# A change to a kernel

A Trainium2 kernel in raw Bass. Each change is traced through the code before it is run; then its result is given, and at the end why.

## The inputs

From the reference program:

~~~python
D_MODEL = 1024
BATCH = 1
SEQ = 512
DEPTH = 2
N_A_LAYERS = DEPTH // 2
N_B_LAYERS = DEPTH - N_A_LAYERS
HEAD_DIM = 64
SB_HEADS = D_MODEL // HEAD_DIM
NSA_HEADS = D_MODEL // HEAD_DIM
NSA_KV_GROUPS = 4
NSA_HPG = NSA_HEADS // NSA_KV_GROUPS
CMP_LEN = 32
CMP_STRIDE = 16
CMP_HIDDEN = 256
SEL_LEN = 64
SEL_TOPK = 16
WINDOW = 512
D_FF = 4 * D_MODEL
ROPE_THETA = 500000.0
ROT_DIM = HEAD_DIM // 4
Q_BLOCK = 128
NORM_EPS = 1e-5
NEG = -1e30
FORCED_SCORE = 1e6
DEPTH_2 = 1
MIX_WIDTH = D_MODEL
SWA_Q_HEADS = 8
SWA_KV_HEADS = 2
SWA_GROUP = SWA_Q_HEADS // SWA_KV_HEADS
WINDOW_2 = 128
BLOCK = 128
DIFF_HEADS = 4
DIFF_VDIM = 2 * HEAD_DIM
SWA_Q_COLS = SWA_Q_HEADS * HEAD_DIM
SWA_KV_COLS = SWA_KV_HEADS * HEAD_DIM
DIFF_QK_COLS = DIFF_HEADS * 2 * HEAD_DIM
DIFF_V_COLS = DIFF_HEADS * DIFF_VDIM
IN_COLS = SWA_Q_COLS + 2 * SWA_KV_COLS + 2 * DIFF_QK_COLS + DIFF_V_COLS
SWA_OUT = SWA_Q_HEADS * HEAD_DIM
DIFF_OUT = DIFF_HEADS * DIFF_VDIM
MEM_LEN = 256
CROSS_HEADS = 4
def setup_inputs(seed=0):
    out = dict(first_inputs(seed))
    for name, value in second_inputs(seed + 1).items():
        if name != "x":
            out[name + "_2"] = value
    return out
def setup_inputs(seed=0):
    import zlib
    import numpy as np
    out = dict(_drawn_inputs(seed))
    spreads = {}
    factors = {'kv_norm': 8.0,
     'nsa_gate_b': 4.53,
     'g_mix_2': 4.641,
     'sinks_2': 8.0,
     'lambda_q1_2': 6.379,
     'lambda_k1_2': 4.569,
     'lambda_k2_2': 4.039,
     'g_diff_2': 5.433,
     'g_cross_2': 8.0,
     'g_mem_2': 8.0,
     'g_mlp_2': 10.011,
     'g_final_2': 8.33}
    for name, (base, spread) in spreads.items():
        noise = np.random.default_rng([zlib.crc32(name.encode()), seed]).standard_normal(out[name].shape)
        drawn = base * np.exp(spread * noise) if base else spread * noise
        out[name] = __import__('jax').numpy.asarray(drawn.astype(out[name].dtype))
    for name, factor in factors.items():
        out[name] = (out[name] * factor).astype(out[name].dtype)
    return out
~~~

## The kernel

This version passes the check below. Parts that the changes do not touch are left out, as marked.

~~~python
import concourse.bass as bass
from concourse import mybir
from concourse.alu_op_type import AluOpType as ALU
from contextlib import ExitStack
import numpy as np
F32 = mybir.dt.float32
F32R = mybir.dt.float32r
I32 = mybir.dt.int32
ACT = mybir.ActivationFunctionType
AXL = mybir.AxisListType
P = 128
S = 512
D = 1024
KT = D // P
QT = S // P
MEM = 256
HD = 64
BLK = 256
CH = 4
NCMP = 31
NCP = 32
EPS = 1e-5
NEG = -1e30
BIG = 3e38
# ... lines 25 to 43 left out
def build_program(nc, dram, out):
    b = FIRST
    with ExitStack() as ctx:
        base = [(nc.sbuf_base + 63) // 64 * 64]
        def place(name, shape, dt=F32, at=None):
# ... lines 49 to 56 left out
        KB = 1024
        x = place("x_res", [P, KT, S])
        HOFF = base[0]
# ... lines 60 to 65 left out
        o_hi = place("o_hi", [P, KT, S], F32R)
        o_lo = place("o_lo", [P, KT, S], F32R)
        AOFF = base[0]
# ... lines 69 to 72 left out
        XOFF = base[0]
# ... lines 74 to 84 left out
        ident = place("ident", [P, P])
# ... lines 86 to 98 left out
        gdiff = place("gdiff", [P, 1])
# ... lines 100 to 139 left out
        od = place("od", [P, 4, S], at=AOFF + 40 * KB)
        f_probs = place("f_probs", [P, 4, 2, 5 * P], at=HOFF)
        f_probsT = place("f_probsT", [P, 2, 2, S], at=HOFF + 20 * KB)
        d_sq = place("d_sq", [P, S], at=XOFF)
        f_min, f_nm, f_sink, f_sum, f_rcp = (place("f_" + n, [P, 4, 2, 2], at=XOFF + (4 + i) * KB)
                                             for i, n in enumerate(("min", "nm", "sink", "sum", "rcp")))
        d_sum = place("d_sum", [P, 4, QT], at=XOFF + 9 * KB)
# ... lines 147 to 154 left out
        ps = ctx.enter_context(nc.psum_tensor("ps", [P, 8, S], F32))
# ... lines 156 to 183 left out
        f_s, f_mx, f_low, f_bias, f_snk, f_p, f_den, f_rc, f_scaled, f_a, f_t, f_c0, f_c1, f_pv, f_hi, f_lo = (sem("f_" + n) for n in (
            "s", "mx", "low", "bias", "snk", "p", "den", "rc", "scaled", "a", "t", "c0", "c1", "pv", "hi", "lo"))
        d_od, d_squared, d_summed, d_std, d_rstd, d_scaled, d_turned, d_hi, d_lo = (sem("d_" + n) for n in (
            "od", "squared", "summed", "std", "rstd", "scaled", "turned", "hi", "lo"))
        def wait(eng, s, value):
            if not isinstance(value, int) or value > 0:
                eng.wait_ge(s, value)
        def f32(ap):
            return ap.bitcast(F32)
# ... lines 193 to 216 left out
        def scalar_tile(act, name, t, squares=True, splits=True):
# ... lines 218 to 224 left out
            for src, n, g, hi, lo in k["splits"] if splits else []:
                act.activation(hi[:, t, 0:n], src[:, t, :], ACT.Copy, scale=g[:, t:t + 1]).then_inc(hhi_ready, 1)
            m = len(k["squares"])
            for p, (src, n, g, into) in enumerate(k["squares"] if squares else []):
                if t > 0:
                    wait(act, acc_ready, k["a0"] + m * (t - 1) + p)
                act.activation((into if t == 0 else sq)[:, 0:n], src[:, t, :], ACT.Square,
                               scale=1.0 if g is None else g[:, t:t + 1]).then_inc(sq_ready, 1)
        def vector_tile(dve, name, t, squares=True, splits=True):
            k = NORMS[name]
            m = len(k["splits"])
            for p, (src, n, g, hi, lo) in enumerate(k["splits"] if splits else []):
                dve.wait_ge(hhi_ready, k["h0"] + m * t + p + 1)
                dve.scalar_tensor_tensor(out=lo[:, t, 0:n], in0=src[:, t, :], scalar=g[:, t:t + 1], in1=f32(hi[:, t, 0:n]),
                                         op0=ALU.mult, op1=ALU.subtract).then_inc(h_ready, 1)
            m = len(k["squares"])
            for p, (src, n, g, into) in enumerate(k["squares"] if squares else []):
                dve.wait_ge(sq_ready, k["s0"] + m * t + p + 1)
                if t > 0:
                    wait(dve, acc_ready, k["a0"] + m * (t - 1) + p)
                    dve.tensor_tensor(into[:, 0:n], into[:, 0:n], sq[:, 0:n], ALU.add).then_inc(acc_ready, 1)
            if k["parts"] == "double" and t == KT - 1:
                dve.wait_ge(acc_ready, k["a1"] - 1)
                dve.scalar_tensor_tensor(out=acc2, in0=acc, scalar=EPS, in1=acc2, op0=ALU.mult, op1=ALU.add).then_inc(acc_ready, 1)
        def tensor_root(pe, name):
            k = NORMS[name]
            wait(pe, std_ready, k["i"])
# ... lines 252 to 282 left out
        def vector_root(dve, name):
# ... lines 284 to 295 left out
            dve.reciprocal(rstd[:, :], rstd[:, :]).then_inc(rstd_ready, 1)
# ... lines 297 to 301 left out
        def scalar_resplit(act):
            act.wait_ge(tile_done, 2 * b["cmp"])
            for t in range(KT):
                act.activation(h_hi[:, t, :], x[:, t, :], ACT.Copy, scale=g_of("mix1")[:, t:t + 1]).then_inc(rhi_ready, 1)
        def vector_resplit(dve):
            for t in range(KT):
                dve.wait_ge(rhi_ready, t + 1)
                dve.scalar_tensor_tensor(out=h_lo[:, t, :], in0=x[:, t, :], scalar=g_of("mix1")[:, t:t + 1],
                                         in1=f32(h_hi[:, t, :]), op0=ALU.mult, op1=ALU.subtract).then_inc(r_ready, 1)
# ... lines 311 to 322 left out
        def scalar_split(act, blk, par, half):
            act.wait_ge(raw_landed[par], 16 * half + 16)
            wait(act, tile_done, 2 * blk - 2)
            act.activation(w_hi[:, par, :, :], w_raw[:, par, :, :], ACT.Copy).then_inc(hi_ready, 1)
        def vector_split(dve, blk, par):
            dve.wait_ge(hi_ready, blk + 1)
            dve.tensor_tensor(w_lo[:, par, :, :], w_raw[:, par, :, :], f32(w_hi[:, par, :, :]), ALU.subtract).then_inc(split_ready, 1)
# ... lines 330 to 337 left out
        def three(pe, o, l_hi, l_lo, r_hi, r_lo, first, last):
            pe.matmul(o, l_hi, r_hi, start=first, stop=False)
            pe.matmul(o, l_hi, r_lo, start=False, stop=False)
            return pe.matmul(o, l_lo, r_hi, start=False, stop=last)
        def tensor_block_T(pe, blk, par, r_hi, r_lo, n, ready=None, tiles=(0, 1), root=None, order=tuple(range(KT)), last=None):
            pe.wait_ge(split_ready, blk + 1)
            for j in tiles:
                pe.wait_ge(tile_free, 2 * blk + j + 1)
# ... lines 346 to 352 stand in the diff
                               r_hi[:, k, 0:n], r_lo[:, k, 0:n], k == order[0], k == order[-1])
                mm.then_inc(tile_done, 1)
                if root is not None and j == 0:
                    tensor_root(pe, root)
        def tensor_block_N(pe, blk, par, plan):
            a_hi, a_lo = (m_hi, m_lo) if plan is MEMORY else (h_hi, h_lo)
            pe.wait_ge(split_ready, blk + 1)
            for j, parts in plan:
# ... lines 361 to 369 left out
        VALUES_A = [(1, [(t, P, P, t * P) for t in range(QT)])]
        def ready(name, split=0):
            return (h_ready, NORMS[name]["h0"] + split, len(NORMS[name]["splits"]))
        def run_between(eng, between, i, u):
            if between is not None and isinstance(i, int) and 2 * i + u in between:
                between[2 * i + u](eng)
        def tensor_linear_T(pe, first, n, r_hi, r_lo, tokens=S, ready=None, root=None, between=None, order=tuple(range(KT)), last=None):
            def step(i, u):
                head = isinstance(i, int) and i + u == 0
                rooted = isinstance(i, int) and 2 * i + u == (1 if root == "mix0" else 0)
                tensor_block_T(pe, first + 2 * i + u, (first + u) % 2, r_hi, r_lo, tokens, ready if head else None,
                               root=root if rooted else None, order=order, last=last if head else None)
                run_between(pe, between, i, u)
            block_steps(pe, n, step, ahead=max(between) // 2 + 1 if between else 1 if ready else 0)
# ... lines 384 to 388 left out
        def scalar_linear(act, first, n, root=None, between=None):
            def step(i, u):
                next_split(act, "scalar", first, i, u)
                if root is not None and isinstance(i, int) and i + u == 0:
# ... lines 393 to 411 left out
        def vector_residual(dve, name):
            first = NORMS[name]["first"]
            for q in range(4):
                next_split(dve, "vector", first, 0, q)
                for j in (0, 1):
                    t = 2 * q + j
                    dve.wait_ge(tile_done, 2 * first + t + 1)
                    dve.tensor_tensor(x[:, t, :], ps[:, 2 * ((first + q) % 2) + j, :], x[:, t, :], ALU.add).then_inc(tile_free, 1)
# ... lines 420 to 445 left out
        def scalar_mlp(act, m, name, following):
            first = b["mlp%d" % m]
            def body(c):
                for q in range(8):
# ... lines 450 to 454 left out
                    for j in (0, 1):
                        t = 2 * q + j
                        n = 8 * (CH * m + c) + t
                        if q < 4:
# ... lines 459 to 461 left out
                            act.activation(o_hi[:, t, :], hid_buf[:, t % 2, :], ACT.Copy).then_inc(hid_hi, 1)
# ... lines 463 to 465 left out
        def vector_mlp(dve, m, name, following):
            first = b["mlp%d" % m]
            def body(c):
                for q in range(8):
# ... lines 470 to 474 left out
                    for j in (0, 1):
                        bank = ps[:, 2 * ((first + q) % 2) + j, :]
                        dve.wait_ge(tile_done, 2 * blk + j + 1)
                        if q >= 4:
                            t = 2 * (q - 4) + j
                            dve.tensor_tensor(x[:, t, :], bank, x[:, t, :], ALU.add).then_inc(tile_free, 1)
# ... lines 481 to 490 left out
                        dve.tensor_tensor(o_lo[:, t, :], hid_buf[:, t % 2, :], f32(o_hi[:, t, :]), ALU.subtract).then_inc(hid_ready, 1)
# ... lines 492 to 563 left out
        def scalar_sb(act):
            def beta(k):
                wait(act, k_a, 2 * (k - 1))
                for i in (0, 1):
                    t, at, w = segment(k, i)
                    act.wait_ge(k_s, 2 * k + i + 1)
                    act.activation(left[:, k % 2, :, at:at + w], ps[:, 2 * i:2 * i + 2, 0:w], ACT.Sigmoid,
                                   scale=-HD ** -0.5).then_inc(k_left, 1)
            def copy(k):
                act.wait_ge(k_t, k + 1)
                wait(act, k_pv, k - 1)
                act.activation(stickT[:, k % 2, :, :].rearrange("p a b -> p (a b)"), flat[:, 4 * S:4 * S + 10 * P],
                               ACT.Copy).then_inc(k_c, 1)
            def high(k):
                if k % 2:
                    act.wait_ge(k_pv, k + 1)
                    act.activation(o_hi[:, k // 2, :], ps[:, 7, :], ACT.Copy).then_inc(k_hi, 1)
# ... lines 581 to 587 left out
        def vector_sb(dve):
# ... lines 589 to 593 left out
            def low(k):
                if k % 2:
                    dve.wait_ge(k_hi, k // 2 + 1)
                    dve.tensor_tensor(o_lo[:, k // 2, :], ps[:, 7, :], f32(o_hi[:, k // 2, :]), ALU.subtract).then_inc(k_lo, 1)
# ... lines 598 to 603 left out
        def pool_sb(pool):
# ... lines 605 to 613 left out
            for a in (0, 1):
                for i in (0, 1):
                    t, at, w = segment(a, i)
                    ins = pool.memset(stick[:, a, :, at + w - 1:at + w], 0.0)
            for k in range(STEPS):
                pool.wait_ge(k_scan, k + 1)
                wait(pool, k_t, k - 1)
                for i in (0, 1):
                    t, at, w = segment(k, i)
                    pool.tensor_tensor(stick[:, k % 2, :, at:at + w - 1], left[:, k % 2, :, at + 1:at + w],
                                       left[:, k % 2, :, at:at + w - 1], ALU.subtract).then_inc(k_a, 1)
# ... lines 625 to 647 left out
        for name, its, scale in [("cross", 2, MEM ** -0.5)]:
# ... lines 649 to 660 left out
        def tensor_attention(pe, name):
            a = ATT[name]
            U = a["units"]
            def scores(it, v):
                ahead = len(a["direct"])
                in_place = isinstance(it, int) and it < ahead
                wait(pe, mx_ready, unit_no(a, it, v))
# ... lines 668 to 670 left out
            def turn(it, v):
                pe.wait_ge(pn_ready, unit_no(a, it, v) + 1)
                wait(pe, pt_copied, unit_no(a, it, v))
# ... lines 674 to 676 left out
            def values(it, v):
                pe.wait_ge(pt_copied, unit_no(a, it, v) + 1)
                if U[v]["opens"]:
                    wait(pe, olo_done, output_no(a, it, v))
# ... lines 681 to 686 left out
        def scalar_attention(act, name):
            a = ATT[name]
            U = a["units"]
            def copy(it, v):
# ... lines 691 to 693 left out
                wait(act, pv_done, n - 1)
                act.activation(probsT[0:rows, U[v]["par"], 0:width], pt[0:rows, 0:width], ACT.Copy).then_inc(pt_copied, 1)
            def expo(it, v):
# ... lines 697 to 699 left out
                for t, at, w, mask in U[v]["regions"]:
                    ins = act.activation(probs[:, par, at:at + w], probs[:, par, at:at + w], ACT.Exp,
                                         bias=stat_nm[:, par, t:t + 1], accum_out=stat_sum[:, par, t:t + 1])
                ins.then_inc(p_ready, 1)
            def high(it, v):
# ... lines 705 to 708 left out
                for mt in range(2):
                    ins = act.activation(o_hi[:, 4 * it + 2 * v + mt, :], ps[:, 6 + mt, :], ACT.Copy)
                ins.then_inc(ohi_done, 1)
            pipelined(act, a["its"], len(U), [(2, copy), (0, expo), (3, high)], ahead=len(a["direct"]))
        def vector_attention(dve, name):
            a = ATT[name]
            U = a["units"]
            def largest(it, v):
# ... lines 717 to 719 left out
                wait(dve, t_done, n - 1)
                dve.sem_inc(begun)
                for t, at, w, mask in U[v]["regions"]:
                    dve.tensor_scalar(probs[:, par, at:at + w], sc[:, at:at + w], a["scale"], None, ALU.mult)
                    ins = dve.tensor_reduce(stat_max[:, par, t:t + 1], sc[:, at:at + w], AXL.X, ALU.max)
                ins.then_inc(mx_ready, 1)
                dve.wait_ge(mx_ready, n + 1)
                dve.tensor_scalar(stat_nm[:, par, :], stat_max[:, par, :], -a["scale"], None, ALU.mult).then_inc(nm_ready, 1)
            def normal(it, v):
# ... lines 729 to 731 left out
                dve.reciprocal(stat_rc[:, par, :], stat_sum[:, par, :]).then_inc(rc_ready, 1)
                dve.wait_ge(rc_ready, n + 1)
                for t, at, w, mask in U[v]["regions"]:
                    ins = dve.tensor_scalar(probs[:, par, at:at + w], probs[:, par, at:at + w], stat_rc[:, par, t:t + 1], None, ALU.mult)
                ins.then_inc(pn_ready, 1)
            def low(it, v):
                if not U[v]["closes"]:
                    return
                r = U[v]["rows"]
                dve.wait_ge(ohi_done, output_no(a, it, v) + 1)
                for mt in range(2):
                    t = 4 * it + 2 * v + mt
                    ins = dve.tensor_tensor(o_lo[:, t, :], ps[:, 6 + mt, :], f32(o_hi[:, t, :]), ALU.subtract)
# ... lines 745 to 751 stand in the diff
            if n < ND:
                t, at, w = segment(n, i)
                return t, at, 0, w
            return SWA_SEGMENTS[n % 2][i]
        def blocks(n):
            return BLOCKS[n % 2] if n < ND else SWA_BLOCKS[n % 2]
        def block_at(n, j, t):
            i = [part(n, i)[0] for i in (0, 1)].index(t)
            return part(n, i)[1] + P * j - part(n, i)[2]
        def diff_rows(c):
            return slice(HD * c, HD * c + HD)
        def tensor_mixed(pe):
# ... lines 764 to 773 stand in the diff
                            q, k = inp[r, 4 + n // 2, P * t:P * t + P], inp[r, 8 + n // 2, 0:w]
                        else:
                            p = n // 2 - 4
                            q, k = inp[r, p, P * t:P * t + P], ka_dup[r, p // 2, k0:k0 + w]
                        mm = pe.matmul(ps[:, 2 * i + e, 0:w], q, k, start=True, stop=True)
                    mm.then_inc(f_s, 1)
            def turn(n):
                if n < ND:
                    pe.wait_ge(f_a, n + 1)
                else:
                    pe.wait_ge(f_scaled, n + 1)
                wait(pe, f_c0, n)
                wait(pe, f_c1, n - ND)
                for e in (0,) if n < ND else (0, 1):
                    for m, (j, t) in enumerate(blocks(n)):
                        at = block_at(n, j, t)
                        mm = pe.transpose(flat[:, (4 + e) * S + P * m:(4 + e) * S + P * m + P], f_probs[:, n % 4, e, at:at + P],
                                          ident[:, :])
                mm.then_inc(f_t, 1)
            def values(n):
                pe.wait_ge(f_c0, n + 1)
                turned = f_probsT[:, n % 2, :, :].rearrange("p a b -> p (a b)")
                if n < ND:
                    h = n // 2
                    if n % 2 == 0:
                        wait(pe, d_od, h - 1)
# ... lines 800 to 802 left out
                else:
                    p = n // 2 - 4
                    pe.wait_ge(f_c1, n - ND + 1)
                    if n % 2 == 0 and p < 2:
                        pe.wait_ge(d_od, 3 + p)
                    if n % 2 == 0 and p >= 2:
                        pe.wait_ge(f_lo, p - 1)
                    for m, (j, t) in enumerate(blocks(n)):
                        for e in (0, 1):
                            mm = pe.matmul(ps[HD * e:HD * e + HD, 6 + p % 2, P * t:P * t + P],
# ... lines 813 to 834 stand in the diff
            def second():
                turn(NF - 2)
                values(NF - 3)
            def third():
                turn(NF - 1)
                values(NF - 2)
            return {6: second, 0: third, 3: lambda: values(NF - 1)}
        def scalar_mixed(act):
            def expo(n):
                act.wait_ge(f_mx, 2 * n + 2)
                bias = f_min
                if n >= ND:
                    act.wait_ge(f_bias, n - ND + 1)
                    act.activation(f_sink[:, n % 4, :, :], f_sink[:, n % 4, :, :], ACT.Exp).then_inc(f_snk, 1)
                    bias = f_nm
                for i in (0, 1):
                    t, at, k0, w = part(n, i)
                    for e in (0, 1):
                        ins = act.activation(f_probs[:, n % 4, e, at:at + w], f_probs[:, n % 4, e, at:at + w], ACT.Exp, scale=-1.0,
                                             bias=bias[:, n % 4, e, i:i + 1], accum_out=f_sum[:, n % 4, e, i:i + 1])
                ins.then_inc(f_p, 1)
            def copy(n):
                act.wait_ge(f_t, n + 1)
                wait(act, f_pv, n - 1)
                w = P * len(blocks(n))
                act.activation(f_probsT[:, n % 2, :, :].rearrange("p a b -> p (a b)")[:, 0:w], flat[:, 4 * S:4 * S + w],
                               ACT.Copy).then_inc(f_c0, 1)
            def high(n):
                if n >= ND and n % 2:
                    p = n // 2 - 4
                    act.wait_ge(f_pv, n + 1)
                    act.activation(o_hi[:, p, :], ps[:, 6 + p % 2, :], ACT.Copy).then_inc(f_hi, 1)
# ... lines 867 to 887 stand in the diff
                for i in (0, 1):
                    t, at, k0, w = part(n, i)
                    dve.wait_ge(f_s, 2 * n + i + 1)
                    mask = m_causal[:, S - w:S] if n < ND else m_swa[:, 2 * P - w:2 * P]
                    for e in (0, 1):
                        ins = dve.tensor_tensor_reduce(f_probs[:, n % 4, e, at:at + w], ps[:, 2 * i + e, 0:w], mask, -HD ** -0.5, BIG,
                                                       ALU.add, ALU.min, f_min[:, n % 4, e, i:i + 1])
                    ins.then_inc(f_mx, 1)
                if n >= ND:
                    p = n // 2 - 4
                    both = lambda ap: ap[:, 2 * p:2 * p + 2].unsqueeze(2).broadcast_to([P, 2, 2])
                    dve.wait_ge(f_mx, 2 * n + 2)
                    dve.tensor_tensor(f_nm[:, n % 4, :, :], f_min[:, n % 4, :, :], both(nsink), ALU.min).then_inc(f_low, 1)
                    dve.wait_ge(f_low, n - ND + 1)
                    dve.tensor_tensor(f_sink[:, n % 4, :, :], f_nm[:, n % 4, :, :], both(sinks), ALU.add).then_inc(f_bias, 1)
            def inverse(n):
                dve.wait_ge(f_p, n + 1)
                if n >= ND:
                    dve.wait_ge(f_snk, n - ND + 1)
                    dve.tensor_tensor(f_sum[:, n % 4, :, :], f_sum[:, n % 4, :, :], f_sink[:, n % 4, :, :], ALU.add).then_inc(f_den, 1)
                    dve.wait_ge(f_den, n - ND + 1)
                dve.reciprocal(f_rcp[:, n % 4, :, :], f_sum[:, n % 4, :, :]).then_inc(f_rc, 1)
            def combine(n):
                if n >= ND:
                    return
                dve.wait_ge(f_scaled, n + 1)
                for i in (0, 1):
                    t, at, k0, w = part(n, i)
                    ins = dve.scalar_tensor_tensor(out=f_probs[:, n % 4, 0, at:at + w], in0=f_probs[:, n % 4, 0, at:at + w],
                                                   scalar=f_rcp[:, n % 4, 0, i:i + 1], in1=f_probs[:, n % 4, 1, at:at + w],
                                                   op0=ALU.mult, op1=ALU.add)
                ins.then_inc(f_a, 1)
            def copy(n):
                if n < ND:
                    return
                dve.wait_ge(f_t, n + 1)
                wait(dve, f_pv, n - 1)
                w = P * len(blocks(n))
                dve.tensor_copy(f_probsT[:, n % 2, 1, 0:w], ps[:, 5, 0:w]).then_inc(f_c1, 1)
            def output(n):
                if n % 2 == 0:
                    return
                if n < ND:
# ... lines 931 to 975 stand in the diff
                for i in (0, 1):
                    t, at, k0, w = part(n, i)
                    if n < ND:
                        ins = pool.tensor_scalar(f_probs[:, n % 4, 1, at:at + w], f_probs[:, n % 4, 1, at:at + w],
                                                 f_rcp[:, n % 4, 1, i:i + 1], neglam[:, 0:1], ALU.mult, ALU.mult)
                        continue
                    for e in (0, 1):
# ... lines 983 to 989 stand in the diff
                    pool.tensor_tensor(d_sq[:, :], od[:, h, :], od[:, h, :], ALU.mult).then_inc(d_squared, 1)
        cs_max, cs_sum, cs_gate, cs_fac = (sem("cs_" + n) for n in ("max", "sum", "gate", "fac"))
        begun = sem("begun")
        GROUPS = 4
        NSA = []
        for g in range(GROUPS):
            NSA.append((g, None, 0, 0))
            NSA += [(g, 2 * g + i, t, br) for i in (0, 1) for t in range(QT) for br in (0, 1)]
# ... lines 998 to 1001 left out
        def n_heads(n):
            return sum(NSA[m][1] is not None for m in range(n))
        def tensor_nsa(pe):
            def scores(n):
                g, p, t, br = NSA[n]
                slot = 2 * (n % 2)
                wait(pe, n_mx, n - 1)
                if p is None:
                    for t in range(QT):
                        for half in (0, 1):
                            for e in (0, 1):
                                r = slice(HD * e, HD * e + HD)
# ... lines 1014 to 1016 left out
                else:
                    w = P * (t + 1)
                    for e in (0, 1):
                        r = slice(HD * e, HD * e + HD)
# ... lines 1021 to 1023 left out
            def turn(n):
                g, p, t, br = NSA[n]
                pe.wait_ge(n_pn, n + 1)
                if p is None:
                    wait(pe, n_c[0], n)
                    for t in range(QT):
                        mm = pe.transpose(ps[:, 4, P * t:P * t + P], pcmp[:, P * t:P * t + P], ident[:, :])
                    mm.then_inc(n_t[0], 1)
                    return
                for e in (0, 1):
                    wait(pe, n_c[e], (n, n_heads(n))[e])
# ... lines 1035 to 1037 left out
            def values(n):
# ... lines 1039 to 1041 left out
                if t + br == 0:
                    wait(pe, n_olo, p - 1)
# ... lines 1044 to 1073 left out
        def scalar_nsa(act):
            def expo(n):
                g, p, t, br = NSA[n]
                if p is None:
                    act.wait_ge(n_nm, g + 1)
                    act.activation(pcmp[:, :], pcmp[:, :], ACT.Exp, scale=HD ** -0.5).then_inc(n_p, 1)
# ... lines 1080 to 1082 left out
                for e in (0, 1):
                    ins = act.activation(n_probs[:, n % 4, e, 0:w], n_probs[:, n % 4, e, 0:w], ACT.Exp, scale=-1.0,
                                         bias=n_min[:, n % 4, e:e + 1], accum_out=n_sum[:, n % 4, e:e + 1])
                ins.then_inc(n_p, 1)
            def copy(n):
                g, p, t, br = NSA[n]
                act.wait_ge(n_t[0], n + 1)
                if p is None:
                    wait(act, n_pv, n_heads(CMP_AT[g - 1]) if g > 1 else 0)
                    act.activation(cmpT[:, g % 2, :], ps[:, 4, :], ACT.Copy).then_inc(n_c[0], 1)
                    return
                wait(act, n_pv, n_heads(n) - 1)
                w = P * (t + 1)
                act.activation(n_probsT[:, n % 2, 0, 0:w], ps[:, 4, 0:w], ACT.Copy).then_inc(n_c[0], 1)
            def high(n):
                p = NSA[n][1]
                if p is not None and LAST_OF[p] == n:
                    act.wait_ge(n_pv, n_heads(n) + 1)
                    act.activation(o_hi[:, p, :], ps[:, 6 + p % 2, :], ACT.Copy).then_inc(n_ohi, 1)
# ... lines 1102 to 1111 left out
        def vector_nsa(dve):
            def largest(n):
# ... lines 1114 to 1116 left out
                if p is None:
                    wait(dve, n_t[0], CMP_AT[g - 1] + 1 if g else 0)
                    for e in (0, 1):
                        s = ps[:, slot + e, 0:8 * NCP].rearrange("p (t h n) -> p t h n", t=QT, h=2)
                        d = pcmp[:, :].rearrange("p (t h o n) -> p t h o n", t=QT, h=2, o=2)[:, :, :, e, :]
                        ins = dve.tensor_tensor(d, s, m_cmp[:, :, :].unsqueeze(2).broadcast_to([P, QT, 2, NCP]), ALU.add)
                    ins.then_inc(n_mx, 1)
                    dve.wait_ge(n_mx, n + 1)
                    dve.tensor_reduce(cstat[:, 0, :], rows_of(pcmp[:, :]), AXL.X, ALU.max).then_inc(cs_max, 1)
                    dve.wait_ge(cs_max, g + 1)
                    dve.tensor_tensor(rows_of(pcmp[:, :]), rows_of(pcmp[:, :]), over_rows(0), ALU.subtract).then_inc(n_nm, 1)
                    return
                w = P * (t + 1)
                if n >= 4:
                    wait(dve, n_t[0], n - 3)
                    wait(dve, n_t[1], n_heads(n - 3))
                for e in (0, 1):
                    ins = dve.tensor_tensor_reduce(n_probs[:, n % 4, e, 0:w], ps[:, slot + e, 0:w], m_causal[:, S - w:S],
                                                   -HD ** -0.5, BIG, ALU.add, ALU.min, n_min[:, n % 4, e:e + 1])
                ins.then_inc(n_mx, 1)
            def inverse(n):
                g, p, t, br = NSA[n]
                dve.wait_ge(n_p, n + 1)
                if p is None:
                    dve.tensor_reduce(cstat[:, 1, :], rows_of(pcmp[:, :]), AXL.X, ALU.add).then_inc(cs_sum, 1)
                    dve.tensor_tensor(cmp4(cstat[:, 2, :]), gates[:, :, 4 * g:4 * g + 4],
                                      anyv[:, :].unsqueeze(2).broadcast_to([P, QT, 4]), ALU.mult).then_inc(cs_gate, 1)
                    dve.wait_ge(cs_sum, 2 * g + 1)
                    dve.reciprocal(cstat[:, 1, :], cstat[:, 1, :]).then_inc(cs_sum, 1)
# ... lines 1146 to 1149 left out
                dve.reciprocal(n_rcp[:, n % 4, :], n_sum[:, n % 4, :]).then_inc(n_rc, 1)
            def copy(n):
# ... lines 1152 to 1156 left out
                wait(dve, n_pv, k - 1)
# ... lines 1158 to 1173 left out
        def pool_nsa(pool):
            pool.wait_ge(g_ready, 1)
            for n in range(NU):
# ... lines 1177 to 1182 left out
                for e in (0, 1):
                    c = 16 * (br + 1) + 2 * p + e
                    ins = pool.tensor_scalar(n_probs[:, n % 4, e, 0:w], n_probs[:, n % 4, e, 0:w], n_rcp[:, n % 4, e:e + 1],
# ... lines 1186 to 1312 left out
        def vector_turned(dve):
# ... lines 1314 to 1316 left out
            for m in range(2):
                four = ps[:, 6, TC * (2 + m):TC * (3 + m)].rearrange("p (g n) -> p g n", g=4).unsqueeze(2).broadcast_to([P, 4, 4, NCMP])
                ins = dve.tensor_copy(cval[:, m, :, :, 0:NCMP], four)
            ins.then_inc(cgel, 1)
        def vector_compressed(dve):
            dve.wait_ge(ccmp, 1)
            dve.tensor_copy(k_cmp[:, :, 0:NCMP], ps[:, 7, 0:TC].rearrange("p (g n) -> p g n", g=4)).then_inc(ccmp_done, 1)
            dve.tensor_copy(v_cmp[:, :, :], ps[:, 6, 0:4 * HD].rearrange("p (g n) -> p g n", g=4)).then_inc(ccmp_done, 1)
        def vector_trig(dve, table):
            done = [10 * table]
            def link(ins):
                done[0] += 1
                ins.then_inc(trig_v, 1)
# ... lines 1330 to 1355 left out
        def vector_consts(dve):
# ... lines 1357 to 1362 left out
            dve.tensor_tensor(lams[:, 4:5], lams[:, 3:4], lams[:, 2:3], ALU.subtract).then_inc(lam_s, 1)
            dve.wait_ge(lam_s, 3)
            dve.tensor_scalar(neglam[:, :], lams[:, 4:5], -LAM_INIT, None, ALU.add).then_inc(lam_s, 1)
            dve.tensor_scalar(nsink[:, :], sinks[:, :], -1.0, None, ALU.mult).then_inc(lam_s, 1)
            dve.tensor_scalar(gdiff[:, :], gdiff[:, :], 1.0 - LAM_INIT, None, ALU.mult).then_inc(lam_s, 1)
# ... lines 1368 to 1373 left out
        def vector_gates(dve):
# ... lines 1375 to 1382 left out
            dve.tensor_tensor(gates[:, :, :], turned, gb, ALU.add).then_inc(tile_free, 1)
# ... lines 1384 to 1386 left out
            dve.tensor_scalar(gates[:, :, :], gates[:, :, :], 1.0, None, ALU.add).then_inc(gsum, 1)
            dve.wait_ge(gsum, 2)
            dve.reciprocal(gates[:, :, :], gates[:, :, :]).then_inc(g_ready, 1)
# ... lines 1390 to 1411 left out
        def _(pool):
# ... lines 1413 to 1420 left out
            for k in range(2):
                for half in range(2):
                    pool.dma_start(ka_dup[HD * half:HD * half + HD, k, :], inp[HD * k:HD * k + HD, 12, :]).then_inc(dup_a, 16)
            pool_mixed(pool)
            pool.wait_ge(f_pv, NF)
            pool.wait_ge(d_turned, 2)
            pool.dma_start(mem[:, :, :], dram["memT"]).then_inc(mem_landed, 16)
        @block.tensor
        def _(pe):
# ... lines 1430 to 1432 left out
            last = tensor_sb(pe)
# ... lines 1434 to 1442 left out
            def turn_queries(pair, then=None):
                def run(pe):
                    pe.wait_ge(tile_free, 4 + 2 * (b["q"] + pair + 1))
                    tensor_rope(pe, 4 + 2 * pair, 2)
                    if then is not None:
                        then(pe)
                return run
            tensor_linear_T(pe, b["q"], 4, h_hi, h_lo, ready=(r_ready, 0, 1), between={
# ... lines 1451 to 1455 left out
            for t in range(QT):
                mm = pe.transpose(ps[:, 2 * par + 1, P * t:P * t + P], gates_T[:, P * t:P * t + P], ident[:, :])
# ... lines 1458 to 1462 left out
            last = tensor_nsa(pe)
            tensor_linear_T(pe, b["nsa_o"], 4, o_hi, o_lo, ready=(n_olo, 0, 1), last=last)
# ... lines 1465 to 1470 left out
            tensor_linear_T(pe, b["in"], 6, h_hi, h_lo, ready=ready("mix2"), root="mix2", between={
                3: turn_tiles(0, 2, 3), 4: turn_tiles(2, 3, 4), 5: turn_tiles(5, 3, 5)})
            blk = b["in"] + 6
            tensor_block_T(pe, blk, blk % 2, h_hi, h_lo, S, tiles=(0,))
            tensor_block_N(pe, blk, blk % 2, VALUES_A)
            turn_tiles(8, 2, 6)(pe)
            tensor_block_N(pe, blk + 1, (blk + 1) % 2, WHOLE)
            turn_tiles(10, 3, 7)(pe)
            tensor_block_N(pe, blk + 2, blk % 2, WHOLE)
            pe.wait_ge(tile_free, 4 + 2 * b["out"])
# ... lines 1481 to 1488 stand in the diff
            pe.wait_ge(tile_free, 4 + 2 * b["co"])
            last = tensor_attention(pe, "cross")
            tensor_linear_T(pe, b["co"], 4, o_hi, o_lo, ready=lambda k: (olo_done, ATT["cross"]["o0"] + k // 2 + 1), last={6: last})
            tensor_mlp(pe, 2, "mlp2")
            tensor_root(pe, "final2")
        @block.scalar
        def _(act):
            for name, t in FIRST_CONSTS:
# ... lines 1497 to 1638 left out
def layout(i):
# ... lines 1640 to 1657 left out
    d = dict(
# ... lines 1659 to 1663 left out
        gdiff=np.ascontiguousarray(i["g_diff_2"][0][:, None]), positions=rows(i["positions_2"][0]))
# ... lines 1665 to 1677 left out
~~~

## The check

Each version is built for the chip and then run in the instruction-level simulator with its race detector on. The run must end, and the outputs must be finite and agree with the reference within bounds. A version can fail by a data race, a semaphore race, a deadlock, NaN or inf, wrong values, a read of memory that it has not written, or a refusal by the build. The simulator fills memory that was never written with NaN and refuses most reads of bytes that still belong to an earlier tile.

## Change 1, to the kernel above

~~~diff
--- before.py
+++ after.py
@@ -346,7 +346,7 @@
                 for k in order:
                     if last is not None and j == 0 and k in last:
                         last[k]()
-                    if ready is not None and j == 0 and (order[0] == 0 or k < order[0]):
+                    if ready is not None and j == 0:
                         wait(pe, *(ready(k) if callable(ready) else (ready[0], ready[1] + ready[2] * k + 1)))
                     w = slice(j * P, j * P + P)
                     mm = three(pe, ps[:, 2 * par + j, 0:n], w_hi[:, par, k, w], w_lo[:, par, k, w],
@@ -745,7 +745,9 @@
                 ins.then_inc(olo_done, 1)
             pipelined(dve, a["its"], len(U), [(1, normal), (0, largest), (3, low)], ahead=len(a["direct"]))
         ND, NF = 8, 16
-        TURN_AT = 14
+        HALF = S // 2
+        turned_diff = lambda h: ps[:, 2 * (h % 2):2 * (h % 2) + 2, HALF:S]
+        halves = lambda ap: ap.rearrange("p (a b) -> p a b", a=2)
         SWA_SEGMENTS = (((0, 0, 0, P), (1, P, 0, 2 * P)), ((2, 0, P, 2 * P), (3, 2 * P, 2 * P, 2 * P)))
         SWA_BLOCKS = (((0, 0), (0, 1), (1, 1)), ((1, 2), (2, 2), (2, 3), (3, 3)))
         def part(n, i):
@@ -764,10 +766,7 @@
             def scores(n):
                 for i in (0, 1):
                     t, at, k0, w = part(n, i)
-                    if n == TURN_AT:
-                        pe.wait_ge(d_lo, 2 * i + 2)
-                    else:
-                        wait(pe, f_mx, 2 * (n - 1) + i + 1)
+                    wait(pe, f_mx, 2 * (n - 1) + i + 1)
                     for e in (0, 1):
                         r = diff_rows(e)
                         if n < ND:
@@ -813,22 +812,21 @@
                                            va[:, j, HD * (p // 2):HD * (p // 2) + HD], turned[:, S * e + P * m:S * e + P * m + P],
                                            start=(n % 2 == 0 and m == 0), stop=(n % 2 == 1 and m == 3))
                 mm.then_inc(f_pv, 1)
-            def turn_diff():
-                for i in (0, 1):
-                    pe.wait_ge(f_mx, 2 * TURN_AT - 1 + i)
-                    for h in (2 * i, 2 * i + 1):
-                        pe.wait_ge(d_scaled, h + 1)
-                        for t in range(QT):
-                            mm = pe.transpose(ps[:, h, P * t:P * t + P], od[:, h, P * t:P * t + P], ident[:, :])
-                    mm.then_inc(d_turned, 1)
+            def turn_diff(i):
+                for h in (2 * i, 2 * i + 1):
+                    pe.wait_ge(d_scaled, h + 1)
+                    wait(pe, d_lo, h - 1)
+                    for t in range(QT):
+                        mm = pe.transpose(turned_diff(h)[:, t // 2, P * (t % 2):P * (t % 2) + P], od[:, h, P * t:P * t + P], ident[:, :])
+                mm.then_inc(d_turned, 1)
             for m in range(NF):
-                if m == TURN_AT:
-                    turn_diff()
                 scores(m)
                 if m >= 3:
                     turn(m - 3)
                 if m >= 4:
                     values(m - 4)
+                if m >= NF - 2:
+                    turn_diff(m - NF + 2)
             turn(NF - 3)
             values(NF - 4)
             pe.wait_ge(f_mx, 2 * NF)
@@ -867,21 +865,21 @@
             def root():
                 act.wait_ge(d_summed, 4)
                 act.activation(d_sum[:, :, :], d_sum[:, :, :], ACT.Sqrt, bias=eps_c[:, 0:1], scale=1.0 / P).then_inc(d_std, 1)
-            def high_diff():
-                for h in range(4):
-                    act.wait_ge(d_turned, h // 2 + 1)
-                    act.activation(o_hi[:, 4 + h, :], ps[:, h, :], ACT.Copy, scale=gdiff[:, 0:1]).then_inc(d_hi, 1)
+            def high_diff(i):
+                for h in (2 * i, 2 * i + 1):
+                    act.wait_ge(d_turned, i + 1)
+                    act.activation(halves(o_hi[:, 4 + h, :]), turned_diff(h), ACT.Copy, scale=gdiff[:, 0:1]).then_inc(d_hi, 1)
             for m in range(NF + 5):
-                if m == TURN_AT:
-                    high_diff()
                 if 1 <= m < NF + 1:
                     expo(m - 1)
-                if m == TURN_AT - 1:
+                if m == 12:
                     root()
                 if 3 <= m < NF + 3:
                     copy(m - 3)
                 if 4 <= m < NF + 4:
                     high(m - 4)
+                if NF - 1 <= m <= NF:
+                    high_diff(m - NF + 1)
         def vector_mixed(dve):
             def largest(n):
                 wait(dve, f_t, n - 3)
@@ -931,45 +929,52 @@
                     h = n // 2
                     dve.wait_ge(f_pv, n + 1)
                     dve.tensor_copy(od[:, h, :], ps[:, 6 + h % 2, :]).then_inc(d_od, 1)
+                    if h == 3:
+                        dve.wait_ge(d_od, 4)
+                        for t in range(QT):
+                            tile = od[:, h, P * t:P * t + P]
+                            ins = dve.tensor_tensor_reduce(d_sq[:, P * t:P * t + P], tile, tile, 1.0, 0.0, ALU.mult, ALU.add,
+                                                           d_sum[:, h, t:t + 1])
+                        ins.then_inc(d_summed, 1)
                     return
                 p = n // 2 - 4
                 dve.wait_ge(f_hi, p + 1)
                 dve.tensor_tensor(o_lo[:, p, :], ps[:, 6 + p % 2, :], f32(o_hi[:, p, :]), ALU.subtract).then_inc(f_lo, 1)
-            def sums(n):
-                if n < ND and n % 2:
-                    dve.wait_ge(d_squared, n // 2 + 1)
-                    dve.tensor_reduce(d_sum[:, n // 2, :], d_sq[:, :].rearrange("p (a b) -> p a b", a=QT), AXL.X,
-                                      ALU.add).then_inc(d_summed, 1)
-            def scale_diff():
-                dve.wait_ge(d_std, 1)
-                dve.reciprocal(d_sum[:, :, :], d_sum[:, :, :]).then_inc(d_rstd, 1)
-                dve.wait_ge(d_rstd, 1)
-                for h in range(4):
+            def sums(h):
+                dve.wait_ge(d_squared, h + 1)
+                dve.tensor_reduce(d_sum[:, h, :], d_sq[:, :].rearrange("p (a b) -> p a b", a=QT), AXL.X,
+                                  ALU.add).then_inc(d_summed, 1)
+            def scale_diff(i):
+                if i == 0:
+                    dve.wait_ge(d_std, 1)
+                    dve.reciprocal(d_sum[:, :, :], d_sum[:, :, :]).then_inc(d_rstd, 1)
+                    dve.wait_ge(d_rstd, 1)
+                for h in (2 * i, 2 * i + 1):
                     tiles = od[:, h, :].rearrange("p (a b) -> p a b", a=QT)
                     dve.tensor_tensor(tiles, tiles, d_sum[:, h, :].unsqueeze(2).broadcast_to([P, QT, P]),
                                       ALU.mult).then_inc(d_scaled, 1)
-            def low_diff():
-                for h in range(4):
+            def low_diff(i):
+                for h in (2 * i, 2 * i + 1):
                     dve.wait_ge(d_hi, h + 1)
-                    dve.scalar_tensor_tensor(out=o_lo[:, 4 + h, :], in0=ps[:, h, :], scalar=gdiff[:, 0:1], in1=f32(o_hi[:, 4 + h, :]),
-                                             op0=ALU.mult, op1=ALU.subtract).then_inc(d_lo, 1)
+                    dve.scalar_tensor_tensor(out=halves(o_lo[:, 4 + h, :]), in0=turned_diff(h), scalar=gdiff[:, 0:1],
+                                             in1=halves(f32(o_hi[:, 4 + h, :])), op0=ALU.mult, op1=ALU.subtract).then_inc(d_lo, 1)
             for m in range(NF + 5):
-                if m == TURN_AT:
-                    low_diff()
                 if m < NF:
                     largest(m)
                 if 2 <= m < NF + 2:
                     combine(m - 2)
                 if 1 <= m < NF + 1:
                     inverse(m - 1)
-                if m == TURN_AT - 1:
-                    scale_diff()
+                if m in (8, 10, 11):
+                    sums((8, 10, 11).index(m))
+                if m in (13, 14):
+                    scale_diff(m - 13)
                 if 3 <= m < NF + 3:
                     copy(m - 3)
                 if 4 <= m < NF + 4:
                     output(m - 4)
-                if 5 <= m < NF + 5:
-                    sums(m - 5)
+                if NF - 1 <= m <= NF:
+                    low_diff(m - NF + 1)
         def pool_mixed(pool):
             for n in range(NF):
                 pool.wait_ge(f_rc, n + 1)
@@ -983,7 +988,7 @@
                         ins = pool.tensor_scalar(f_probs[:, n % 4, e, at:at + w], f_probs[:, n % 4, e, at:at + w],
                                                  f_rcp[:, n % 4, e, i:i + 1], None, ALU.mult)
                 ins.then_inc(f_scaled, 1)
-                if 5 <= n < 13 and n % 2:
+                if n in (5, 7, 9):
                     h = (n - 5) // 2
                     pool.wait_ge(d_od, h + 1)
                     wait(pool, d_summed, h)
@@ -1481,8 +1486,8 @@
             pe.wait_ge(rope_ready, 25)
             pe.wait_ge(dup_a, 64)
             last = tensor_mixed(pe)
-            pe.wait_ge(d_lo, 4)
-            tensor_linear_T(pe, b["out"], 4, o_hi, o_lo, ready=(f_lo, 0, 1), order=(4, 5, 6, 7, 0, 1, 2, 3), last=last)
+            tensor_linear_T(pe, b["out"], 4, o_hi, o_lo, ready=lambda k: (f_lo, k + 1) if k < 4 else (d_lo, k - 3),
+                            order=(4, 5, 6, 7, 0, 1, 2, 3), last=last)
             tensor_linear_T(pe, b["ckv"], 4, m_hi, m_lo, tokens=MEM, ready=ready("cross"), root="cross")
             tensor_linear_N(pe, b["ckv"] + 4, 4, MEMORY)
             tensor_linear_T(pe, b["cq"], 4, h_hi, h_lo, ready=ready("cross", 1))
~~~

### Trace

1. The diff, in order.
 - `tensor_block_T`: the `ready` wait now runs for every `k` when `j == 0`.
 - `TURN_AT` goes. `turned_diff(h)` names columns 256:512 of banks 0,1 (h even) or 2,3 (h odd). `halves` views 512 columns as 2 by 256.
 - `scores`: the `d_lo` wait at n=14 goes, and `f_mx` is always waited on.
 - `turn_diff(i)`: called after `values` at m=14 and 15, with the `f_mx` wait removed. It waits on `d_scaled` and on `d_lo >= h-1`.
 - ACT: `root` at m=12, `high_diff` at m=15 and 16.
 - DVE: the squares of h=3 move into `output(7)`, `sums` runs at m=8,10,11, `scale_diff` at 13,14, `low_diff` at 15,16.
 - Pool: squares at n=5,7,9 only.
 - Main: `pe.wait_ge(d_lo, 4)` goes. `ready` becomes `(f_lo, k+1)` for k<4 and `(d_lo, k-3)` otherwise.

2. Does the moved sum chain hang? Pool n=5 needs `d_od` 1 (`output(1)`, DVE m=5). `sums(0)` at m=8 gives `d_summed` 1, which releases Pool n=7. `sums(1)` at m=10 gives 2, which releases n=9, whose `d_od` 3 came at m=9. `sums(2)` at m=11 gives 3, and `output(7)` later in m=11 gives 4. That last one needs `f_pv` 8, from `values(7)` at PE m=11, which needs `copy(7)` at ACT m=10. ACT `root` at m=12 follows `expo(11)`, so DVE `inverse(11)` is not blocked. The chain runs forward.

3. Is `d_sq` written for h=3 while Pool still writes it? Pool's last write is n=9, and `sums(2)` waited on `d_squared` 3. The DVE write comes after that, and after the `d_od` 4 wait, which also covers its read of `od`. The operands follow the existing `tensor_tensor_reduce` form: product times 1.0, add from 0.0. All are in SBUF. Closed by `dve.wait_ge(d_squared, h + 1)`.

4. Does `turn_diff` hang? At m=14 it needs `d_scaled` 2, given by DVE m=13. At m=15 it needs `d_scaled` 4 (DVE m=14) and `d_lo` 1 and 2 (DVE m=15). `low_diff(0)` needs `d_hi` from ACT m=15, which needs `d_turned` 1 from PE m=14. `output(11)`, which precedes it, needs `f_pv` 12 from `values(11)`, issued before `turn_diff(1)`. No cycle.

5. Do the transposes share bytes with scores? For n>=8 a segment width is at most 2P=256, so scores use columns 0:256 of banks 0 to 3, and `turned_diff` uses 256:512. `scores(14)` waited `f_mx` 28, so no older wide score is unread. The bytes are disjoint.

6. Are the banks kept apart? PE m=14 issues `scores(14)` into banks 0 to 3, then `turn(11)`, `values(10)`, then transposes into banks 0,1 and 2,3. DVE `largest(14)` reads bank 0 after `f_s` 29 and bank 2 after `f_s` 30. `turn_diff(0)` waits only on `d_scaled` 1 and 2, given at DVE m=13, before `largest(14)`; for h=0 and 1, `wait(pe, d_lo, h - 1)` gets -1 and 0 and emits nothing. So PE writes and DVE reads one bank on all partitions with nothing between them. The removed `pe.wait_ge(f_mx, 2 * TURN_AT - 1 + i)` was that order. The Trainium skill's page on PSUM states that two engines on the same bank and quadrant at once collide even at disjoint columns. The same appears at m=15: `scores(15)` waits only on `f_mx` 29 and 30 and writes bank 0, while ACT `high_diff(0)` may be reading it. A fault if the detector works by bank.

7. Is there also an overlap in bytes? After m=15 PE runs `turn(13)`, `values(12)`, `pe.wait_ge(f_mx, 32)`, then the output projection. Its first tile, j=0, writes `ps[:, 2 * par + 0, 0:512]`, which is bank 0 or bank 2 whichever parity `b["out"]` has. Bank 0 columns 256:512 then hold half of turned h=2, and bank 2 half of turned h=3.

8. What holds the first matmul, k=4? `ready(4)` is `(d_lo, 1)`, already met, since `turn_diff(1)` itself waited `d_lo` 2. The `tile_free` target 2*blk+1 lies below the 4+2*b["out"] already waited on before the mixed section. `split_ready` could hold it only if the split came after `low_diff(1)` on DVE.

9. Could the split come after the whole of `vector_mixed`? `output(15)` on DVE needs `f_hi` 4, from ACT after `f_pv` 16, which is `values(15)`, run from `last` at k=3 inside this same j=0 tile. A first split placed after `vector_mixed` would hang even the passing code, so that split is earlier, and no split inside the mixed loops is printed. `split_ready` does not order it against `low_diff(1)`.

10. Readers of those bytes: ACT `high_diff(1)` at m=16 comes after `expo(15)` and after `copy(13)`, which waits for `turn(13)`. DVE `low_diff(1)` comes later still, at `d_hi` 3 and 4. PE, past `turn(13)`, needs only `values(12)` and `f_mx` 32 (DVE m=15) before the start=True matmul at k=4 overwrites the full 512 columns. The waits that would protect them, `d_lo` 3 at k=6 and `d_lo` 4 at k=7, stand after the overwrite. The deleted `pe.wait_ge(d_lo, 4)`, if kept, would give that order.

11. Other places. The wider `ready` test at k=0..3 asks `f_lo` 1 to 4. At k=3 `values(15)` is issued before the wait, and the earlier pairs were released by `second` and `third`, so no hang. Callers with the default order already met the old condition, and their waits are unchanged. `o_hi` and `o_lo` tiles 4 to 7 are published through `d_lo` per tile, matching `k - 3`.

12. Weighing: the sum chain and the loops should run. Two unordered pairs remain: PE transposes against DVE score reads in one bank at m=14, and the projection's first matmul over turned h=2 or h=3 while ACT and DVE still have to read it. The first is met earlier as a bank conflict; the second overlaps in bytes and needs no bank rule. Wrong values would follow from the second, but the race detector should report first. The forecast is a data race.

Verdict before the run: it fails with a data race (chance of passing: 4 in 100).

### Result

The version failed with a data race.

~~~text
PsumBankConflict: PSUM bank conflict (core 0): PE WRITE(ps) and the earlier DVE READ(ps) both use PSUM bank 0, partitions 0-31, and nothing orders them: the earlier instruction is DVE instruction #1245 and engine PE is only synchronized with DVE instructions through #1243.
Prior Instruction I-15048 : DVE TENSOR_TENSOR_REDUCE_ADD_MIN wait:S[f_s]>=29 out=[dt.float32@f_probs_128_set+2560:[[5120, 128], [1, 128]], dt.float32@f_min_131_set+8:[[16, 128], [1, 1]]] in=[dt.float32@ps_set:[[4096, 128], [1, 128]], dt.float32@m_swa_68_set+128:[[256, 128], [1, 128]], 300000000000000000000000000000000000000, -0.125] isa_opcode=174 verify=True op_name=TENSOR_TENSOR_REDUCE_ADD_MIN rd1_en=True subdim=0 shape=CustomDveShape.TTSS imm2=0.0 row=2 perf_max=0 stateful=False 
Current Instruction I-7779 :  PE Matmult wait:S[d_scaled]>=1 out=[dt.float32@ps_set+256:[[4096, 128], [1, 128]]] in=[dt.float32@ident_70_set:[[128, 128], [1, 128]], dt.float32@od_127_set:[[2048, 128], [1, 128]]] start_tensor_calc=True stop_tensor_calc=True is_transpose=True tile_size=(128, 128) tile_position=(0, 0) 
~~~

## Trying a fix

Step 6 found it: DVE #1245 is the score read of `largest(14)` in bank 0 (`f_s` 29); PE's transpose, waiting only for `d_scaled` 1, knows DVE through #1243. Step 6's second pair, `scores(15)` against `high_diff(0)`, and step 10's overwrite also need orders.

~~~diff
--- before.py
+++ after.py
@@ -768,4 +768,6 @@
                     t, at, k0, w = part(n, i)
                     wait(pe, f_mx, 2 * (n - 1) + i + 1)
+                    if n == NF - 1:
+                        pe.wait_ge(d_hi, i + 1)
                     for e in (0, 1):
                         r = diff_rows(e)
@@ -816,4 +818,5 @@
                 for h in (2 * i, 2 * i + 1):
                     pe.wait_ge(d_scaled, h + 1)
+                    pe.wait_ge(f_mx, 2 * (NF - 2 + i) + h % 2 + 1)
                     wait(pe, d_lo, h - 1)
                     for t in range(QT):
@@ -879,6 +882,6 @@
                 if 4 <= m < NF + 4:
                     high(m - 4)
-                if NF - 1 <= m <= NF:
-                    high_diff(m - NF + 1)
+                if NF - 2 <= m < NF:
+                    high_diff(m - NF + 2)
         def vector_mixed(dve):
             def largest(n):
@@ -1487,4 +1490,5 @@
             pe.wait_ge(dup_a, 64)
             last = tensor_mixed(pe)
+            pe.wait_ge(d_lo, 4)
             tensor_linear_T(pe, b["out"], 4, o_hi, o_lo, ready=lambda k: (f_lo, k + 1) if k < 4 else (d_lo, k - 3),
                             order=(4, 5, 6, 7, 0, 1, 2, 3), last=last)
~~~

`f_mx` 29 and 30 hold the first transposes behind the score reads, `d_hi` 1 and 2 hold `scores(15)`, and `d_lo` 4 holds the projection. The new risk is deadlock: with `high_diff(0)` left at m=15, `copy(12)` before it would need `turn(12)`, which follows `scores(15)`. At m=14 it needs only `turn_diff(0)`. `low_diff(1)` needs `turn(13)`, which precedes the projection's wait. Wrong values in the moved sums could still show, though nothing printed suggests them. Chance of passing: 87 in 100.

The patched version passed the check.

The run confirms that the patch cures the fault; no chip ran it, and no hunk was tested alone. "also need orders" is false of `scores(15)`: it already preceded `high_diff(0)` through `copy(12)`. Moving `high_diff` created that need; the `d_hi` wait in `scores(15)` also orders `largest(15)` behind `high_diff(0)`. "needs only" leaves out the `copy(11)` ahead, which waits for `turn(11)`; PE runs that before `turn_diff(0)`, so it adds no cycle. `d_lo` 4 gives up the projection's release tile by tile for k of 4 to 7.

## Why change 1 failed

The deciding rule is in the message and in the Trainium skill's page on PSUM: two engines in one bank and quadrant at once raise `PSUM_COLLISION`, disjoint columns included. The kernel before the change waited for `f_mx` 27 and 28 before transposing, and held `scores(14)` on `d_lo`. The change puts the transposes behind `scores(14)` in the same banks, so they must be ordered with `largest(14)`, as by waiting for `f_mx` 29 and 30. `wait(pe, d_lo, h - 1)` emits nothing for h=0 and 1, and the `f_mx` 27 and 28 that `scores(14)` still waits for do not cover `largest(14)`. A chip would be harmed whenever the accesses coincide; not run.

The trace in hindsight. The forecast was right. Step 6 decided it, naming the very pair in the message; its condition "if the detector works by bank" is settled.

Step 11 is false at "the earlier pairs were released by `second` and `third`": pairs 0 and 1 come from `values(9)` and `values(11)` in the loop, pair 2 from `second`; `third` issues `turn(15)` and `values(14)`, which finish no pair.

Step 6 is false at "while ACT `high_diff(0)` may be reading it": at m=15 ACT runs `copy(12)` and `high(11)` before `high_diff(0)`, and these wait for `f_t` 13 and `f_pv` 12, which PE gives only after `scores(15)`. It is also false at "was that order": the removed wait's 27 and 28 cover `largest(13)`, and `scores(14)` still waits for them; what kept `largest(14)` apart from the transposes was their place before `scores(14)`, whose `f_s` `largest(14)` waits for.

What nothing orders there is DVE `largest(15)`, which reads banks 0 to 3, against `high_diff(0)`, which reads the same banks. The skill page on PSUM counts a read against a read as a collision too, so step 12 is short by this pair at "Two unordered pairs remain"; the first run stopped before it.

The patched version orders that pair: `scores(15)` waits for `d_hi` 1 and 2, and `largest(15)` waits for those scores. The overwrite of steps 7 to 10 was not reached by the failing run; `d_lo` 4 shuts it out whichever bank the first projection tile takes. Steps 8 and 9 rest on left-out splits.

To carry over. When a change moves an access into unused columns of a PSUM bank, check that it is ordered with every access of another engine, read or write, to that bank in the same quadrant, because disjoint columns do not separate them.
